# A change to a kernel

A Trainium2 kernel in raw Bass. Each change is traced through the code before it is run; then its result is given, and at the end why.

## The inputs

From the reference program:

~~~python
D_MODEL = 1024
BATCH = 1
SEQ = 256
DEPTH = 2
GRID_W = 64
CTX_LEN = 256
N_MIXERS = 3
Q_BLOCK = 128
ROPE_THETA = 10000.0
NORM_EPS = 1e-6
N_MOD = 6
MLA_HEADS = 8
MLA_Q_LORA = 512
MLA_KV_LORA = 256
MLA_NOPE = 128
MLA_ROPE = 64
MLA_V = 128
CONV_WIDTH = 3
CONV_DIM = D_MODEL
GQA_HEADS = 16
GQA_KV_HEADS = 8
GQA_HEAD_DIM = 128
MOE_GROUPS = 4
MOE_EXPERTS_PER_GROUP = 8
MOE_EXPERTS = MOE_GROUPS * MOE_EXPERTS_PER_GROUP
MOE_TOP_K = 2
MOE_FF = 512
MOE_BLOCK = 128
N_A_LAYERS = DEPTH // 2
N_B_LAYERS = DEPTH - N_A_LAYERS
RMS_EPS = 1e-6
GATED_NORM_EPS = 1e-5
SSM_EXPAND = 2
SSM_D_INNER = SSM_EXPAND * D_MODEL
SSM_HEAD_DIM = 64
SSM_N_HEADS = SSM_D_INNER // SSM_HEAD_DIM
SSM_N_GROUPS = 8
SSM_D_STATE = 128
SSM_CONV = 4
SSM_CHUNK = 128
SSM_CONV_DIM = SSM_D_INNER + 2 * SSM_N_GROUPS * SSM_D_STATE
SSM_IN_DIM = SSM_D_INNER + SSM_CONV_DIM + SSM_N_HEADS
ATT_PATTERNS = ((128, 1), (512, 4), (2048, 16))
ATT_N_GROUPS = len(ATT_PATTERNS)
ATT_HEAD_DIM = 128
def setup_inputs(seed=0):
    out = dict(first_inputs(seed))
    for name, value in second_inputs(seed + 1).items():
        if name != "x":
            out[name + "_2"] = value
    return out
def setup_inputs(seed=0):
    import zlib
    import numpy as np
    out = dict(_drawn_inputs(seed))
    spreads = {}
    factors = {'mla_g_q': 8.0,
     'mla_g_kv': 5.9,
     'a_norm_2': 3.796,
     'ssm_conv_b_2': 4.102,
     'ssm_d_2': 53.328,
     'ssm_norm_2': 5.718,
     'kv_norm_2': 8.0,
     'b_norm_2': 8.0,
     'ffn_norm_2': 5.367}
    for name, (base, spread) in spreads.items():
        noise = np.random.default_rng([zlib.crc32(name.encode()), seed]).standard_normal(out[name].shape)
        drawn = base * np.exp(spread * noise) if base else spread * noise
        out[name] = __import__('jax').numpy.asarray(drawn.astype(out[name].dtype))
    for name, factor in factors.items():
        out[name] = (out[name] * factor).astype(out[name].dtype)
    return out
~~~

## The kernel

This version passes the check below. Parts that the changes do not touch are left out, as marked.

~~~python
import itertools
from contextlib import ExitStack
import numpy as np
import concourse.bass as bass
from concourse import mybir
from concourse.alu_op_type import AluOpType as ALU
F32 = mybir.dt.float32
F32R = mybir.dt.float32r
I32 = mybir.dt.int32
U32 = mybir.dt.uint32
ACT = mybir.ActivationFunctionType
AX = mybir.AxisListType
P = 128
BANK = 512
SLOT = 4096
RING = 6
HALF = SLOT // 2
D = 1024
KD = D // P
SEQ = 256
# ... lines 21 to 24 left out
MLA_NOPE = 128
MLA_ROPE = 64
# ... lines 27 to 37 left out
D_INNER = 2048
HEAD_P = 64
HEADS = D_INNER // HEAD_P
SSM_G = 8
STATE = 128
HG = HEADS // SSM_G
# ... lines 44 to 50 left out
ATT_D = 128
ROPE_DIM = ATT_D // 4
# ... lines 53 to 65 left out
    at, out = 0, {}
# ... lines 67 to 73 left out
    at, out = 0, {}
# ... lines 75 to 84 left out
    def up(self, *key):
        self.n += self.step
        if key:
            self.mark(*key)
        return self.sem, self.step
    def mark(self, *key):
        assert self.known or key not in self.values, key
        assert not self.known or self.values[key] == self.n, key
        self.values[key] = self.n
    def at(self, *key):
        return self.sem, self.values[key] if self.known else 1
# ... lines 96 to 101 left out
        self.engine, self.passed = engine, {}
    def wait_ge(self, sem, value):
        if value > self.passed.get(sem, 0):
            self.passed[sem] = value
            self.engine.wait_ge(sem, value)
# ... lines 107 to 117 left out
        self.tensor, self.size, self.at, self.rounded = tensor, size, 0, rounded
    def take_twins(self, *shape):
        at = self.at
        plain = self.take(*shape)
        self.at = at
# ... lines 123 to 125 left out
    def take(self, *shape, tensor=None):
        n = int(np.prod(shape))
        view = shaped((tensor or self.tensor)[:, self.at:self.at + n], shape)
        self.at += n
        assert self.at <= self.size, (self.at, self.size)
        return view
# ... lines 132 to 138 left out
def across(ap, n, dim=1):
    shape = list(ap.shape)
    return ap.unsqueeze(dim).broadcast_to([*shape[:dim], n, *shape[dim:]])
# ... lines 142 to 146 left out
        self.turn, self.held, self.emptied = 0, set(), [self.first] * len(self.psum)
    def next(self, signal, *key):
        while self.turn in self.held:
            self.turn = (self.turn + 1) % len(self.psum)
        b, self.turn = self.turn, (self.turn + 1) % len(self.psum)
        (before, name), self.emptied[b], self.table[key] = self.emptied[b], (signal, key), b
        return self.psum[b], before.at(*name)
# ... lines 154 to 157 left out
    def of(self, *key):
        return self.psum[self.table[key]]
# ... lines 160 to 162 left out
        self.slots, self.rounded = zip(*[k.twins(f"ring_{i}", [P, SLOT]) for i in range(RING)])
        self.landed = [k.counted(f"ring_landed_{i}", 16) for i in range(RING)]
# ... lines 165 to 167 left out
        self.number, self.half, self.freed = 0, 0, [(self.k.constants, ("constants",))] * RING
        self.halves = {}
# ... lines 170 to 172 left out
        self.halves = {}
    def half_of(self, area):
        return self.slots[area // 2][:, (area % 2) * HALF:(area % 2 + 1) * HALF]
class Chunk:
    def __init__(self, k, name, *pieces, split=True):
        self.k, self.ring, self.name, self.pieces, self.split = k, k.ring, name, pieces, split
        self.size = max(first + int(np.prod(shape)) for shape, first, *_ in pieces)
        self.number = 0
    def fetch(self, e, w):
        ring = self.ring
        self.number = ring.number
        slot = self.number % RING
        signal, key = ring.freed[slot]
        w.wait_ge(*signal.at(*key))
# ... lines 187 to 189 left out
        for shape, first, source, *part in self.pieces:
            view = shaped(ring.slots[slot][:, first:first + int(np.prod(shape))], shape)
            e.dma_start(part[0](view) if part else view, source).then_inc(*ring.landed[slot].up())
        ring.landed[slot].mark(self.name)
    def landed(self):
        return self.ring.landed[self.number % RING].at(self.name)
# ... lines 196 to 200 left out
    def high(self):
        return self.cut(self.ring.rounded, 1)
    def low(self):
        return self.cut(self.ring.rounded)
    def round_scalar(self, e, w):
        ring, n = self.ring, self.size
        w.wait_ge(*self.landed())
        signal, key = self.before
        w.wait_ge(*signal.at(*key))
        e.activation(ring.rounded[(self.number + 1) % RING][:, 0:n].bitcast(F32R), ring.slots[self.number % RING][:, 0:n],
                     ACT.Copy).then_inc(*self.k.act.up("high", self.name))
    def rest_vector(self, e, w):
        ring, slot, n = self.ring, self.number % RING, self.size
        w.wait_ge(*self.k.act.at("high", self.name))
# ... lines 215 to 220 stand in the diff
    def __init__(self, k, name, n_k, source):
        self.k, self.ring, self.name, self.n_k, self.source, self.number = k, k.ring, name, n_k, source, 0
        self.first = name[-1] * n_k
    def view(self):
        return self.ring.half_of(self.area).rearrange("p (k n) -> p k n", k=self.n_k)
    def fetch(self, e, w):
        ring = self.ring
        self.number, ring.half = ring.half, ring.half + 1
        self.area = self.number % (2 * RING)
        signal, key = ring.halves.get(self.area, ring.freed[self.area // 2])
        ring.halves[self.area] = (self.k.pe, ("half free", self.number))
        w.wait_ge(*signal.at(*key))
        e.dma_start(self.view(), self.source).then_inc(*ring.half_landed[self.area].up(self.name))
    def landed(self):
        return self.ring.half_landed[self.area].at(self.name)
class Modulation:
    def __init__(self, k, layer, first, steps, row):
        self.k, self.layer, self.first, self.end, self.row = k, layer, first, first + steps, row
# ... lines 239 to 243 left out
    def step_tensor(self, e, w, at, turn=True):
        k, chunk = self.k, self.chunks[at]
        bank, emptied = k.banks.next(k.act, "mod row", self.layer, at)
        w.wait_ge(*emptied)
        w.wait_ge(*chunk.landed())
# ... lines 249 to 256 left out
    def turn_tensor(self, e, w, at):
        k = self.k
        bank, emptied = k.banks.next(k.dve, "mod part", self.layer, at)
# ... lines 260 to 263 left out
        end.then_inc(*k.pe.up("mod turn", self.layer, at))
    def close_tensor(self, e, w):
        self.turn_tensor(e, w, self.end - 1)
    def step_scalar(self, e, w, at):
        k = self.k
        w.wait_ge(*k.pe.at("mod row", self.layer, at))
        if at - 2 >= self.first:
            w.wait_ge(*k.pe.at("mod turn", self.layer, at - 2))
        bank = k.banks.of("mod row", self.layer, at)
        e.activation(self.row(at), bank[:, :], ACT.Copy).then_inc(*k.act.up("mod row", self.layer, at))
    def step_vector(self, e, w, at):
        k, dve = self.k, self.k.dve
        parts = k.banks.of("mod part", self.layer, at)[:, :].rearrange("p (t j c) -> p t c j", t=4, j=4)[:, :, 0:2, :]
        w.wait_ge(*k.pe.at("mod turn", self.layer, at))
        e.tensor_reduce(k.mod[:, self.layer, 4 * at:4 * at + 4, :], parts, AX.X, ALU.add
                        ).then_inc(*dve.up("mod part", self.layer, at))
    def close_vector(self, e, w):
# ... lines 281 to 286 left out
        for which, (j, norm) in enumerate(((1, "norm_mix"), (4, "norm_ffn"))):
            if tiles.start <= j * KD and (j + 1) * KD <= tiles.stop:
                w.wait_ge(*dve.now())
                e.scalar_tensor_tensor(k.gain[:, self.layer, which, :, :], mod[:, j * KD:(j + 1) * KD, :], 1.0,
                                       along(k.col(norm)[:, self.layer, :], 2), ALU.add, ALU.mult
                                       ).then_inc(*dve.up("gain", self.layer, which))
class Squares:
    def __init__(self, k, name, T, buffers, per=1):
        self.k, self.name, self.T, self.buffers, self.per = k, name, T, buffers, per
    def square_scalar(self, e, w, n, value, ready):
        k = self.k
        w.wait_ge(*ready)
        if n >= 2:
            w.wait_ge(*k.pe.at("sum", self.name, n - 2))
        e.activation(self.buffers[n % 2], value, ACT.Square).then_inc(*k.act.up("square", self.name, n))
    def open_tensor(self, e, w):
        k = self.k
        _, emptied = k.banks.next(k.dve, "mean", self.name)
        k.banks.hold("mean", self.name)
        w.wait_ge(*emptied)
    def tile_tensor(self, e, w, n, final):
        k, buf = self.k, self.buffers[n % 2]
        w.wait_ge(*k.act.at("square", self.name, n))
# ... lines 310 to 314 left out
    def tokens_tensor(self, e, w, n, cols, final):
        k, buf = self.k, self.buffers[n % 2]
        w.wait_ge(*k.act.at("square", self.name, n))
# ... lines 318 to 325 left out
class Kernel:
# ... lines 327 to 333 left out
        self.banks = Banks(self.psum, (self.constants, ("constants",)))
        self.ring = Ring(self)
        self.layout, ncol = column_layout()
        self.row_at, nrow = row_layout()
        self.cols, self.rows = self.sb("cols", [P, ncol]), self.sb("rows", [P, nrow])
        self.mats = self.sb("mats", [P, len(MATS), P])
        self.X = self.sb("residual", [P, KD, SEQ + CTX])
# ... lines 341 to 343 left out
        self.gain = self.sb("gain", [P, 2, 2, KD, 2])
# ... lines 345 to 353 left out
        at = -(-self.nc.sbuf_base // 32) * 32
# ... lines 355 to 358 left out
    def col(self, name):
        at, shape = self.layout[name]
        return shaped(self.cols[:, at:at + int(np.prod(shape))], shape)
    def row(self, name):
        at, n = self.row_at[name]
# ... lines 364 to 380 left out
    def turn(self, e, out, in_, rows=P):
        return e.transpose(out, in_, self.mats[0:rows, 0, 0:rows])
    def product3(self, e, w, out, weights, values, n_k, ready, tiles=None, weights_move=False, start=True, stop=True):
        ends = []
        for n, (a, b) in enumerate(((0, 0), (0, 1), (1, 0))):
            w.wait_ge(*ready[a])
            for k in range(n_k):
                if tiles:
                    w.wait_ge(*tiles(b, k))
                lhs, rhs = (values[b](k), weights[a](k)) if weights_move else (weights[a](k), values[b](k))
                end = e.matmul(out, lhs.bitcast(F32R), rhs.bitcast(F32R), start=start and n == 0 and k == 0,
                               stop=stop and n == 2 and k == n_k - 1)
            ends.append(end)
        return ends
    def linear3_tensor(self, e, w, chunk, tag, first, n, values, n_k, T, empties, tiles=None, after=None):
        pe, (high,), (low,) = self.pe, chunk.high(), chunk.low()
        for t in range(n):
            bank, emptied = self.banks.next(empties(first + t), tag, first + t)
            w.wait_ge(*emptied)
            cols = slice(t * P, (t + 1) * P)
            ends = self.product3(e, w, bank[:, 0:T], (lambda k: high[:, k, cols], lambda k: low[:, k, cols]), values, n_k,
                                 chunk.ready(), tiles)
            if t == n - 1:
                ends[1].then_inc(*pe.up("free", chunk.number + 1))
# ... lines 405 to 409 left out
        bank, emptied = self.banks.next(self.dve, "mean", name)
# ... lines 411 to 433 left out
            e.tensor_tensor(low(k).bitcast(F32R), value(k), high(k), ALU.subtract).then_inc(*self.dve.up(tag, "low", k))
# ... lines 435 to 445 left out
    def modulated_parts_vector(self, e, w, tag, layer, T, high, low):
        halves = [(c, slice(c * SEQ, (c + 1) * SEQ)) for c in range(T // SEQ)]
# ... lines 448 to 460 left out
    def modulated_parts_scalar(self, e, w, tag, layer, T, high):
        for k in range(KD):
            for c in range(T // SEQ):
                cols = slice(c * SEQ, (c + 1) * SEQ)
# ... lines 465 to 468 left out
    def gated_vector(self, e, w, tag, m, T, layer, j):
        out = self.banks.of(tag, m)
        w.wait_ge(*self.pe.at(tag, m))
        for c in range(T // SEQ):
            cols = slice(c * SEQ, (c + 1) * SEQ)
# ... lines 474 to 507 left out
class Mla:
    def __init__(self, k):
        self.k, a, T = k, k.a, SEQ + CTX
        self.T, self.tables = T, k.counted("tables_landed", 16)
        ar = k.arena()
        self.CQ = ar.take(4, SEQ)
        ar.at = 0
        self.S = [ar.take(BANK) for _ in range(2)]
# ... lines 516 to 526 left out
        self.x_parts = (lambda i: x_high[:, i, :]), (lambda i: k.A_rounded[:, i, :])
# ... lines 528 to 542 left out
        for c in range(2):
            pieces, heads = [], slice(4 * c, 4 * c + 4)
# ... lines 545 to 556 left out
        for at in range(3):
# ... lines 558 to 567 left out
        for at in range(7, 12):
# ... lines 569 to 571 left out
    def tensor(self, e, w):
        k, T = self.k, self.T
        pe, act, dve, banks = k.pe, k.act, k.dve, k.banks
        k.mean_tensor(e, w, "mla in", k.A, KD, T, D)
        for at in range(4):
# ... lines 577 to 579 left out
        high, low = self.w_dkv.high(), self.w_dkv.low()
        for m in range(3):
            which, cols = (0, slice(m * P, (m + 1) * P)) if m < 2 else (1, slice(0, P))
            bank, emptied = banks.next(dve if m < 2 else act, "ckv", m)
            w.wait_ge(*emptied)
            ends = k.product3(e, w, bank[:, :], [lambda i, v=v: v[which][:, i, cols] for v in (high, low)], self.x_parts, KD,
# ... lines 586 to 679 left out
    def scalar(self, e, w):
        k, T = self.k, self.T
        pe, act, dve, banks = k.pe, k.act, k.dve, k.banks
        for at, n, view in ((0, SEQ, self.cos), (SEQ, SEQ, self.sin), (2 * SEQ, P, self.rot)):
# ... lines 684 to 688 left out
        for at in range(3):
# ... lines 690 to 709 left out
        scale = float(MLA_NOPE + MLA_ROPE) ** -0.5
# ... lines 711 to 753 left out
        k, T = self.k, self.T
        pe, act, dve, pool, banks = k.pe, k.act, k.dve, k.pool, k.banks
        k.mean_vector(e, w, "mla in", T, NORM_EPS)
        k.root_vector(e, w, "mla in", T)
        for at in range(3):
# ... lines 759 to 772 left out
        for buf, n_k, n, name, gain in ((self.CQ, 4, SEQ, "cq", "g_q"), (self.CKV, 2, T, "ckv", "g_kv")):
# ... lines 774 to 850 left out
class Moe:
    def __init__(self, k, layer, T, cap, before):
        self.k, self.layer, self.T, self.cap, self.before, a = k, layer, T, cap, before, k.a
# ... lines 854 to 860 left out
        ar = k.arena()
        self.table = ar.take(EXPERTS, 2, NT)
        self.column = ar.take(2, NT)
        self.slots, self.zero = ar.take(P), ar.take(P)
# ... lines 865 to 881 left out
        self.both, self.tmp = ar.take(NT, EXPERTS), ar.take(NT, EXPERTS)
# ... lines 883 to 890 left out
        self.gate, self.up = (a[n][layer].rearrange("x (h p j) n -> x p h j n", h=2, p=P) for n in ("moe_w_gate", "moe_w_up"))
# ... lines 892 to 898 left out
        self.key = ("moe", layer)
# ... lines 900 to 912 left out
        for name, cols in (("moe_w_group", slice(0, GROUPS)), ("moe_w_expert", slice(GROUPS, GROUPS + EXPERTS))):
# ... lines 914 to 940 left out
    def gate_up_tensor(self, e, bank, x, n, gate, up):
        cap, ends = self.cap, [None, None]
# ... lines 943 to 966 left out
        k, layer, T, NT, key = self.k, self.layer, self.T, self.NT, self.key
        pe, act, dve, pool, banks = k.pe, k.act, k.dve, k.pool, k.banks
# ... lines 969 to 975 left out
        bank, emptied = banks.next(dve, key, "logits")
# ... lines 977 to 998 left out
        bank, emptied = banks.next(dve, key, "ranks")
# ... lines 1000 to 1081 left out
        k, layer, T, NT, cap, key = self.k, self.layer, self.T, self.NT, self.cap, self.key
        pe, act, dve, banks = k.pe, k.act, k.dve, k.banks
# ... lines 1084 to 1141 left out
        k, layer, T, NT, cap, key = self.k, self.layer, self.T, self.NT, self.cap, self.key
        pe, act, dve, banks = k.pe, k.act, k.dve, k.banks
# ... lines 1144 to 1219 left out
        bank = banks.of(key, "ranks")
# ... lines 1221 to 1284 left out
        k, at = self.k, self.k.X[:, m, 0:self.T]
# ... lines 1286 to 1302 left out
    def more_views(self):
        slots = self.k.ring.slots
# ... lines 1305 to 1317 left out
                                    ).then_inc(self.more["landed"].sem, 16)
                    e.dma_start(self.more_views()[2].rearrange("p (k n) -> p k n", k=KF),
                                self.down[bass.ds(x, 1)].rearrange("x p k n -> p (x k) n")
                                ).then_inc(self.more["landed"].sem, 16)
# ... lines 1322 to 1326 left out
        gate, up, down = (view.rearrange("p (k n) -> p k n", k=n) for view, n in zip(self.more_views(), (KD, KD, KF)))
# ... lines 1328 to 1424 left out
class Conv:
    def __init__(self, k, before):
        self.k, self.before, a = k, before, k.a
        ar = k.arena()
# ... lines 1429 to 1432 left out
        self.w_out = [k.weights(("conv out", n), a["conv_w_out"][0], KD, n * 512, 512) for n in range(2)]
        self.x_parts = k.parts_of_A()
# ... lines 1435 to 1444 left out
        k, T = self.k, SEQ
        act, dve, banks = k.act, k.dve, k.banks
        k.meet(w, self.before)
        for chunk, (part, first) in zip(self.w_in, self.tiles):
# ... lines 1449 to 1460 left out
    def scalar(self, e, w):
        k, T = self.k, SEQ
        pe, act, dve, banks, taps = k.pe, k.act, k.dve, k.banks, k.col("conv_w")
# ... lines 1464 to 1466 left out
        def halve(m):
            w.wait_ge(*dve.at(("conv", 0), m))
            e.activation(self.Z_high[:, m, :].bitcast(F32R), self.Z[:, m, :], ACT.Copy).then_inc(*act.up("z high", m))
        for n, (part, first) in enumerate(self.tiles):
            (self.w_in + self.w_out)[n + 1].round_scalar(e, w)
            for m in range(first, first + 4):
                if part == 1:
                    w.wait_ge(*pe.at(("conv", 1), m))
                    e.activation(self.C[:, m, :], banks.of(("conv", 1), m)[:, 0:T], ACT.Copy).then_inc(*act.up(("conv", 1), m))
# ... lines 1476 to 1488 left out
    def vector(self, e, w):
        k, T = self.k, SEQ
        pe, act, dve, pool, banks, taps = k.pe, k.act, k.dve, k.pool, k.banks, k.col("conv_w")
# ... lines 1492 to 1494 left out
        def halve(m):
            w.wait_ge(*act.at("z high", m))
            e.tensor_tensor(self.Z_low[:, m, :].bitcast(F32R), self.Z[:, m, :], self.Z_high[:, m, :], ALU.subtract
                            ).then_inc(*dve.up("z low", m))
        w.wait_ge(*pool.at("conv pads"))
        for n, (part, first) in enumerate(self.tiles):
# ... lines 1501 to 1532 left out
class Between:
# ... lines 1534 to 1552 left out
    def vector(self, e, w):
        k, gain = self.k, self.k.col("final_1")
# ... lines 1555 to 1564 left out
class Ssm:
    def __init__(self, k, before):
# ... lines 1567 to 1571 left out
        self.pad = SSM_CONV - 1
        self.PB, self.acc = ar.take(4, SEQ + self.pad), ar.take(4, SEQ)
        self.dt, self.acs, self.eacs, self.adt = (ar.take(NC, HEADS) for _ in range(4))
        self.t1, self.t2, self.tail = ar.take(NC, HEADS), ar.take(NC, HEADS), ar.take(HEADS)
# ... lines 1576 to 1585 stand in the diff
        self.w_xbc = [k.weights(("ssm xbc", n), w_in, KD, D_INNER + n * 512, 512) for n in range(8)]
        dt_cols = w_in.rearrange("(k p) n -> p k n", p=P)[:, :, D_INNER + 4096:D_INNER + 4096 + HEADS]
        self.w_dt = Chunk(k, "ssm dt", ((KD, HEADS), 0, dt_cols))
        self.w_out = [k.weights(("ssm out", n), a["ssm_w_out_2"][0], 16, n * 256, 256) for n in range(4)]
        self.squares = Squares(k, "ssm out", SEQ, [k.rstd[:, 0:SEQ], k.rstd[:, SEQ:]])
    def prepare_scalar(self, e, w):
        self.w_xbc[0].round_scalar(e, w)
    def prepare_vector(self, e, w):
        self.w_xbc[0].rest_vector(e, w)
    def by_tokens(self, c):
        return [lambda i, x=x: x(i)[:, c * P:(c + 1) * P] for x in self.x_parts]
# ... lines 1597 to 1600 left out
    def by_head(self, view):
        return view.rearrange("p m (h d) -> p m h d", d=HEAD_P)
    def along_heads(self, row, grp):
        return along(row[:, grp * HG:(grp + 1) * HG].rearrange("p (m h) -> p m h", m=2), HEAD_P)
# ... lines 1605 to 1625 stand in the diff
        w.wait_ge(*emptied)
        w.wait_ge(*k.dve.at("ssm adt"))
        n = self.NC * HEADS
        e.matmul(bank[:, 0:n], k.mat("upto"), self.adt.rearrange("p c h -> p (c h)"), start=True, stop=True)
        e.matmul(bank[:, P:P + HEADS], k.mat("ones"), self.adt[:, 0, :], start=True, stop=True).then_inc(*k.pe.up("ssm sums"))
# ... lines 1631 to 1648 left out
    def scores_tensor(self, e, w, s):
        k = self.k
        grp, c = divmod(s, self.NC)
        cols = slice(c * P, (c + 1) * P)
# ... lines 1653 to 1660 left out
        e.matmul(bank[:, :], k.mat("ones"), self.R[s % 2], start=True, stop=True).then_inc(*k.pe.up("decay", s))
    def z_tensor(self, e, w, s):
# ... lines 1663 to 1670 left out
        for i in range(12 * half, 12 * half + 12):
            (a, b), j = ((0, 0), (0, 1), (1, 0))[i // KD], i % KD
            w.wait_ge(*chunk.ready()[a])
            end = e.matmul(bank[:, :], values[b](j).bitcast(F32R), parts[a][:, j, :].bitcast(F32R), start=i == 0,
                           stop=i == 3 * KD - 1)
            if c == self.NC - 1 and i == 2 * KD - 1:
                end.then_inc(*pe.up("free", chunk.number + 1))
        if half:
            end.then_inc(*pe.up("ssm z", n, c))
            if c == self.NC - 1:
                pe.mark("free", chunk.number)
# ... lines 1682 to 1684 left out
    def sums_of_step_tensor(self, e, w, s):
        k, pe, banks = self.k, self.k.pe, self.k.banks
        grp, c = divmod(s, self.NC)
        bank, emptied = banks.next(k.dve, "diag", s)
        w.wait_ge(*emptied)
        w.wait_ge(*k.pool.at("xc", s))
# ... lines 1691 to 1697 stand in the diff
            bank, emptied = banks.next(k.act, "state", grp)
            w.wait_ge(*emptied)
            w.wait_ge(*k.act.at("bt", grp // 4))
            w.wait_ge(*k.pool.at("xd", grp))
            e.matmul(bank[:, 0:256], self.BT[:, grp * STATE:(grp + 1) * STATE], self.XD, start=True, stop=True
# ... lines 1703 to 1721 left out
    def first_out_tensor(self, e, w, tiles, final):
        k, pe, chunk = self.k, self.k.pe, self.w_out[0]
        parts, values = (chunk.high()[0], chunk.low()[0]), self.y_parts()
        for m in range(2):
# ... lines 1726 to 1730 left out
            ends = []
            for n, (a, b) in enumerate(((0, 0), (0, 1), (1, 0))):
                w.wait_ge(*chunk.ready()[a])
# ... lines 1734 to 1738 left out
            if final:
                if m == 1:
                    ends[1].then_inc(*pe.up("free", chunk.number + 1))
                ends[2].then_inc(*pe.up("ssm out", m))
                k.banks.drop("ssm out", m)
        if final:
            pe.mark("free", chunk.number)
    def tensor(self, e, w):
        k, T = self.k, SEQ
        pe, act, dve = k.pe, k.act, k.dve
        k.meet(w, self.before)
        for n, chunk in enumerate(self.w_xbc):
            k.linear3_tensor(e, w, chunk, "ssm xbc", 4 * n, 4, self.x_parts, KD, T, lambda m: act,
# ... lines 1752 to 1757 stand in the diff
                self.xs_tensor(e, w, n - 1)
        self.bt_tensor(e, w)
        self.scores_tensor(e, w, 0)
# ... lines 1761 to 1783 left out
    def scalar(self, e, w):
# ... lines 1785 to 1793 left out
        def xs(q, c):
            w.wait_ge(*pe.at("xs", q, c))
            e.activation(self.of_pair(q, c), banks.of("xs", q, c)[:, :].rearrange("p (m d) -> p m d", m=4), ACT.Copy
                         ).then_inc(*act.up("xs", q, c))
        w.wait_ge(*pool.at("ssm pads"))
        for m in range(32):
            if m % 4 == 0:
                for chunk in self.next_chunks(m // 4):
# ... lines 1802 to 1812 stand in the diff
                w.wait_ge(*dve.at("ssm sums"))
                e.activation(self.tail, self.tail, ACT.Exp).then_inc(*act.up("tail"))
                e.activation(self.eacs, self.acs, ACT.Exp).then_inc(*act.up("eacs"))
            if m >= 4:
# ... lines 1817 to 1819 left out
            e.activation(self.PB[:, m % 4, self.pad:], banks.of("ssm xbc", m)[:, 0:T], ACT.Copy
                         ).then_inc(*act.up("ssm xbc", m))
            w.wait_ge(*act.now())
            e.activation(self.acc[:, m % 4, :], self.PB[:, m % 4, 0:T], ACT.Copy, scale=taps[:, m, 0:1]
# ... lines 1824 to 1828 left out
        for q in range(2):
            w.wait_ge(*pe.at("bt", q))
            e.activation(self.BT[:, q * 512:(q + 1) * 512], banks.of("bt", q)[:, :], ACT.Copy).then_inc(*act.up("bt", q))
        def scores(s):
# ... lines 1833 to 1835 left out
            e.activation(self.CB[s % 2], banks.of("cb", s)[:, 0:P], ACT.Copy).then_inc(*act.up("cb", s))
            w.wait_ge(*dve.at("decay", s))
            e.activation(self.E[s % 2], self.E[s % 2], ACT.Exp).then_inc(*act.up("decay", s))
# ... lines 1839 to 1843 left out
        def square(n):
            for c in range(NC):
                w.wait_ge(*(pool if n < 3 else dve).at("gated", n, c))
                for j in range(2):
                    if n or c:
# ... lines 1849 to 1854 stand in the diff
            e.activation(ss, ss, ACT.Sqrt).then_inc(*act.up("ssm root", n))
        scores(0)
        for s in range(self.steps):
            if s + 1 < self.steps:
                scores(s + 1)
# ... lines 1860 to 1868 stand in the diff
                    w.wait_ge(*pe.at("off", grp - 1))
                e.activation(self.PREV, banks.of("state", grp)[:, 0:256], ACT.Copy).then_inc(*act.up("state", grp))
# ... lines 1871 to 1876 stand in the diff
            for m in (2 * n - 2, 2 * n - 1):
                if m >= 0:
                    self.squares.square_scalar(e, w, m, k.X[:, m, 0:T], dve.at("ssm out", m))
        self.then.prepare_scalar(e, w)
        for m in (6, 7):
            self.squares.square_scalar(e, w, m, k.X[:, m, 0:T], dve.at("ssm out", m))
# ... lines 1883 to 1891 left out
    def scale(self, e, w, engine, n):
# ... lines 1893 to 1897 left out
    def vector(self, e, w):
        k, NC, T = self.k, self.NC, SEQ
        pe, act, dve, pool, banks = k.pe, k.act, k.dve, k.pool, k.banks
        dt, t1, t2, adt, acs = self.dt, self.t1, self.t2, self.adt, self.acs
# ... lines 1902 to 1932 left out
        def cumulated():
            bank = banks.of("ssm sums")
            w.wait_ge(*pe.at("ssm sums"))
            e.tensor_copy(acs.rearrange("p c h -> p (c h)"), bank[:, 0:NC * HEADS]).then_inc(*dve.up())
            tt(self.tail, bank[:, P:P + HEADS], acs[:, 0, :], ALU.subtract, "ssm sums")
        taps = k.col("ssm_conv_w")
        for m in range(32):
            if m % 4 == 0:
                for chunk in self.next_chunks(m // 4):
                    chunk.rest_vector(e, w)
            buf = self.acc[:, m % 4, :]
            w.wait_ge(*act.at("ssm tap", m))
            for j in range(1, SSM_CONV):
                if j > 1:
                    w.wait_ge(*dve.now())
# ... lines 1948 to 1958 stand in the diff
        def decay(s):
            grp, c = divmod(s, NC)
            if s >= 2:
                w.wait_ge(*pe.at("diag", s - 2))
            w.wait_ge(*pe.at("decay", s))
# ... lines 1964 to 1978 stand in the diff
            w.wait_ge(*pool.at("skip", s))
            w.wait_ge(*pe.at("diag", s))
            e.tensor_tensor(y, banks.of("diag", s)[:, 0:256].rearrange("p (m d) -> p m d", m=2), y, ALU.add
                            ).then_inc(*dve.up("diag", s))
            if c:
# ... lines 1984 to 1986 left out
                for h in range(HG):
                    head, y1 = grp * HG + h, y[:, h // 2, h % 2 * HEAD_P:(h % 2 + 1) * HEAD_P]
                    end = e.scalar_tensor_tensor(y1, banks.of("off", grp)[:, h * HEAD_P:(h + 1) * HEAD_P],
# ... lines 1990 to 1992 left out
        def mean(n):
            ss = self.ss[:, :, 2 * n:2 * n + 2]
            w.wait_ge(*act.at("ssm square", n, NC - 1, 1))
            e.tensor_scalar(ss, ss, 1.0 / 256.0, GATED_EPS, ALU.mult, ALU.add).then_inc(*dve.up("ssm mean", n))
        def invert(n):
            ss = self.ss[:, :, 2 * n:2 * n + 2]
            w.wait_ge(*act.at("ssm root", n))
            e.reciprocal(ss, ss).then_inc(*dve.up("ssm norm", n))
        gain = k.col("ssm_norm")
        highs, lows = self.y_parts()
        def part(n):
            for q in (2 * n, 2 * n + 1):
# ... lines 2005 to 2014 stand in the diff
                dve.mark("ssm y", q)
        decay(0)
        weigh(0)
        for s in range(self.steps):
            if s + 1 < self.steps:
                decay(s + 1)
# ... lines 2021 to 2028 stand in the diff
        self.gate(e, w, dve, 3)
        mean(3)
        invert(3)
        w.wait_ge(*dve.now())
        self.scale(e, w, dve, 3)
        part(3)
        for n in range(4):
            if n < 3:
                self.w_out[n + 1].rest_vector(e, w)
# ... lines 2038 to 2044 left out
    def gpsimd(self, e, w):
# ... lines 2046 to 2050 left out
        def ramp(s):
            grp, c = divmod(s, NC)
            if s >= 2:
                w.wait_ge(*pe.at("decay", s - 2))
# ... lines 2055 to 2057 left out
        def values(s):
# ... lines 2059 to 2064 left out
            if c == 0:
# ... lines 2066 to 2069 left out
                e.tensor_tensor(self.by_head(self.XD), xc, self.along_heads(self.tail, grp), ALU.mult).then_inc(*pool.up("xd", grp))
            e.tensor_tensor(x, x, self.along_heads(k.row("d_skip"), grp), ALU.mult).then_inc(*pool.up("skip", s))
        def masked(s):
            w.wait_ge(*act.at("cb", s))
            if s >= 2:
                w.wait_ge(*dve.at("weighted", s - 2))
            e.tensor_tensor(self.CB_masked[s % 2], self.CB[s % 2], upto, ALU.mult).then_inc(*pool.up("masked", s))
# ... lines 2077 to 2094 left out
class Ffn:
# ... lines 2096 to 2117 left out
    def tensor(self, e, w):
# ... lines 2119 to 2121 left out
        for n, chunk in enumerate(self.w_up):
            parts = chunk.high(), chunk.low()
            for t in range(2):
                bank, emptied = banks.next(act, key, "up", 2 * n + t)
                w.wait_ge(*emptied)
                for j in range(2):
                    weights = [lambda i, v=v: v[j][:, i, t * P:(t + 1) * P] for v in parts]
                    ends = k.product3(e, w, bank[:, j * T:(j + 1) * T], weights, self.x_parts, KD, chunk.ready(),
                                      k.norm_tiles(key))
                if t == 1:
                    ends[1].then_inc(*pe.up("free", chunk.number + 1))
                ends[2].then_inc(*pe.up(key, "up", 2 * n + t))
# ... lines 2134 to 2139 left out
        for n, (chunk, (first, n_k)) in enumerate(zip(self.w_down, self.down)):
            (high,), (low,), final = chunk.high(), chunk.low(), n + 1 == len(self.down)
            for m in range(KD):
# ... lines 2143 to 2145 left out
                ends = k.product3(e, w, outs[m][:, 0:T], weights, values, n_k, chunk.ready(), h_ready, start=n == 0, stop=final)
                if m == KD - 1:
                    ends[1].then_inc(*pe.up("free", chunk.number + 1))
                    ends[2].then_inc(*pe.up("free", chunk.number))
                    if final:
                        pe.mark(key, "out", m)
                elif final:
                    ends[2].then_inc(*pe.up(key, "out", m))
# ... lines 2154 to 2159 left out
    def scalar(self, e, w):
# ... lines 2161 to 2164 left out
        def make_h(m):
# ... lines 2166 to 2169 left out
            e.activation(self.H_high[:, m, :].bitcast(F32R), self.H[:, m, :], ACT.Copy).then_inc(*act.up(key, "h high", m))
# ... lines 2171 to 2238 left out
class Dilated:
    def __init__(self, k, before):
# ... lines 2241 to 2251 left out
        plain, rounded = (x.rearrange("p k t -> p (k t)") for x in (k.A, k.A_rounded))
# ... lines 2253 to 2265 left out
        scale = float(ATT_D) ** -0.5
# ... lines 2267 to 2286 left out
    def tensor(self, e, w):
# ... lines 2288 to 2298 left out
        def heads(n, last):
# ... lines 2300 to 2303 left out
            for j in range(2):
                cols = slice((t + j) * P, (t + j + 1) * P)
                ends = k.product3(e, w, bank[:, j * T:(j + 1) * T], (lambda i: high[:, i, cols], lambda i: low[:, i, cols]),
# ... lines 2307 to 2314 left out
        def tokens(chunk, cols, dst_at):
            (high,), (low,), n = chunk.high(), chunk.low(), cols.stop - cols.start
            for c in range(2):
                bank, emptied = banks.next(act, "att v", dst_at, c)
                w.wait_ge(*emptied)
                ends = k.product3(e, w, bank[:, 0:n], (lambda i: high[:, i, cols], lambda i: low[:, i, cols]),
                                  [lambda i, x=x: x(i)[:, c * P:(c + 1) * P] for x in self.k_parts], KD, chunk.ready(),
                                  weights_move=True)
# ... lines 2323 to 2439 left out
    def vector(self, e, w):
        k, T, R = self.k, SEQ, ROPE_DIM
# ... lines 2442 to 2466 left out
        def softmax(h, q):
# ... lines 2468 to 2470 left out
            for first, count in self.score_banks(q):
                lo, size = first * n, count * n
# ... lines 2473 to 2482 left out
        def values(h, q):
            out, cols = banks.of("att o", h, q)[:, 0:P], slice(q * P, (q + 1) * P)
# ... lines 2485 to 2507 left out
class Finish:
# ... lines 2509 to 2520 left out
    def vector(self, e, w):
        k, gain = self.k, self.k.col("final_2")
# ... lines 2523 to 2613 left out
def _vectors(v):
# ... lines 2615 to 2625 left out
    cols = np.concatenate([parts[n].reshape(P, -1) for n in column_layout()[0]], axis=1)
# ... lines 2627 to 2651 left out
~~~

## The check

Each version is built for the chip and then run in the instruction-level simulator with its race detector on. The run must end, and the outputs must be finite and agree with the reference within bounds. A version can fail by a data race, a semaphore race, a deadlock, NaN or inf, wrong values, a read of memory that it has not written, or a refusal by the build. The simulator fills memory that was never written with NaN and refuses most reads of bytes that still belong to an earlier tile. The race detector takes semaphore waits and drains, with what follows from them, as order. Queue order serves between TensorE's matmuls and transposes, except in the row-tile case below; on another engine it does not order a compute instruction's write after an earlier compute instruction's read, whatever the distance. It also counts as data races, when nothing orders them, two engines on one PSUM bank and 32-partition quadrant, reads included; two matmuls from different row tiles of one tiling mode into one bank and quadrant; and two Pool instructions in which different Q7 cores both read or both write the same 16 partitions, the cores being counted from each operand's start partition. A wait on an engine's compute instruction covers its earlier compute instructions. Most reads of SBUF or PSUM bytes last written under another tensor's name are refused, padding included.

## Change 1, to the kernel above

~~~diff
--- before.py
+++ after.py
@@ -215,6 +215,23 @@
         e.tensor_tensor(ring.rounded[slot][:, 0:n].bitcast(F32R), ring.slots[slot][:, 0:n],
                         ring.rounded[(self.number + 1) % RING][:, 0:n], ALU.subtract
                         ).then_inc(*self.k.dve.up("low", self.name))
+    def round_piece_scalar(self, e, w, q):
+        ring, cols = self.ring, slice(q * self.size // 4, (q + 1) * self.size // 4)
+        w.wait_ge(*self.landed())
+        signal, key = self.before
+        w.wait_ge(*signal.at(*key))
+        e.activation(ring.rounded[(self.number + 1) % RING][:, cols].bitcast(F32R), ring.slots[self.number % RING][:, cols],
+                     ACT.Copy).then_inc(*self.k.act.up("high", self.name, q))
+        if q == 3:
+            self.k.act.mark("high", self.name)
+    def rest_piece_vector(self, e, w, q):
+        ring, slot, cols = self.ring, self.number % RING, slice(q * self.size // 4, (q + 1) * self.size // 4)
+        w.wait_ge(*self.k.act.at("high", self.name, q))
+        e.tensor_tensor(ring.rounded[slot][:, cols].bitcast(F32R), ring.slots[slot][:, cols],
+                        ring.rounded[(self.number + 1) % RING][:, cols], ALU.subtract
+                        ).then_inc(*self.k.dve.up("low", self.name, q))
+        if q == 3:
+            self.k.dve.mark("low", self.name)
     def ready(self):
         return self.k.act.at("high", self.name), self.k.dve.at("low", self.name)
 class Half:
@@ -1576,10 +1593,12 @@
         self.neg_a, self.ss = ar.take(HEADS), ar.take(NC, SSM_G)
         self.BT = self.PB.rearrange("p a b -> p (a b)")[:, 0:SSM_G * STATE]
         idle = lambda n: k.X[:, 2 * n:2 * n + 2, SEQ:]
-        self.R, self.E = [idle(0), idle(1)], [idle(2), idle(3)]
-        self.CB, self.CB_masked = [ar.take(P), ar.take(P)], [ar.take(P), ar.take(P)]
-        self.XC, self.XD = [ar.take(2, P), ar.take(2, P)], ar.take(2, P)
+        halves = lambda m: k.X[:, m, SEQ:].rearrange("p (a t) -> p a t", a=2)
+        self.R, self.E = [idle(0), idle(1)], [ar.take(HG, P), ar.take(HG, P)]
+        self.CB, self.CB_masked = ([halves(m)[:, n, :] for n in range(2)] for m in (4, 5))
+        self.XC, self.XD = [halves(6), halves(7)], ar.take(2, P)
         self.PREV, self.squared = ar.take(2 * P), [ar.take(2, P), ar.take(2, P)]
+        self.by_heads = ar.take(SEQ)
         self.x_parts = k.parts_of_A()
         w_in = a["ssm_w_in_2"][0]
         self.w_z = [k.weights(("ssm z", n), w_in, KD, n * 512, 512) for n in range(4)]
@@ -1605,21 +1624,28 @@
     def y_parts(self):
         return (lambda i: self.XBC_rounded[:, i, :]), (lambda i: self.Z_low[:, :, i * P:(i + 1) * P])
     def y_ready(self, part, i):
-        return self.k.dve.at("ssm y low" if part else "ssm y high", i)
+        return self.k.dve.at("ssm y low", i) if part else self.k.act.at("ssm y high", i)
     def sync(self, e, w):
         for chunk in self.w_xbc[:1] + [self.w_dt] + self.w_xbc[1:] + self.w_z + self.w_out:
             chunk.fetch(e, w)
     def dt_tensor(self, e, w):
         k, pe = self.k, self.k.pe
+        bank, emptied = k.banks.next(k.act, "ssm dt heads")
+        w.wait_ge(*emptied)
+        (high,), (low,) = self.w_dt.high(), self.w_dt.low()
+        ends = k.product3(e, w, bank[0:HEADS, 0:SEQ], (lambda i: high[:, i, :], lambda i: low[:, i, :]), self.x_parts, KD,
+                          self.w_dt.ready())
+        ends[1].then_inc(*pe.up("free", self.w_dt.number + 1))
+        ends[2].then_inc(*pe.up("ssm dt heads"))
+        pe.mark("free", self.w_dt.number)
+    def dt_turn_tensor(self, e, w):
+        k = self.k
         bank, emptied = k.banks.next(k.dve, "ssm dt")
         w.wait_ge(*emptied)
-        (high,), (low,) = self.w_dt.high(), self.w_dt.low()
+        w.wait_ge(*k.act.at("ssm dt heads"))
         for c in range(self.NC):
-            ends = k.product3(e, w, bank[:, c * HEADS:(c + 1) * HEADS], (lambda i: high[:, i, :], lambda i: low[:, i, :]),
-                              self.by_tokens(c), KD, self.w_dt.ready(), weights_move=True)
-        ends[1].then_inc(*pe.up("free", self.w_dt.number + 1))
-        ends[2].then_inc(*pe.up("ssm dt"))
-        pe.mark("free", self.w_dt.number)
+            end = k.turn(e, bank[:, c * HEADS:(c + 1) * HEADS], self.by_heads[0:HEADS, c * P:(c + 1) * P], HEADS)
+        end.then_inc(*k.pe.up("ssm dt"))
     def sums_tensor(self, e, w):
         k = self.k
         bank, emptied = k.banks.next(k.dve, "ssm sums")
@@ -1691,7 +1717,7 @@
         w.wait_ge(*k.dve.at("weighted", s))
         for h in range(HG):
             m, cols = h // 2, slice(h % 2 * HEAD_P, (h % 2 + 1) * HEAD_P)
-            end = e.matmul(bank[:, h * HEAD_P:(h + 1) * HEAD_P], self.E[s % 2][:, m, h % 2 * P:(h % 2 + 1) * P],
+            end = e.matmul(bank[:, h * HEAD_P:(h + 1) * HEAD_P], self.E[s % 2][:, h, :],
                            self.XC[s % 2][:, m, cols], start=True, stop=True)
         end.then_inc(*pe.up("diag", s))
         if c == 0:
@@ -1752,6 +1778,8 @@
                              k.norm_tiles("ssm x") if n == 0 else None)
             if n == 0:
                 self.dt_tensor(e, w)
+            if n == 1:
+                self.dt_turn_tensor(e, w)
             if n == 4:
                 self.sums_tensor(e, w)
             if 1 <= n <= 4:
@@ -1802,11 +1830,15 @@
                     chunk.round_scalar(e, w)
             if m in (8, 9, 12, 13, 16, 17, 20, 21):
                 xs(m // 4 - 2, m % 4)
-            if m == 10:
+            if m == 4:
+                w.wait_ge(*pe.at("ssm dt heads"))
+                e.activation(self.by_heads[0:HEADS, :], banks.of("ssm dt heads")[0:HEADS, 0:T], ACT.Copy
+                             ).then_inc(*act.up("ssm dt heads"))
+            if m == 13:
                 w.wait_ge(*dve.at("ssm abs"))
                 e.activation(self.t1, self.t1, ACT.Exp, scale=-1.0).then_inc(*act.up("ssm exp"))
                 e.activation(self.neg_a, k.row("a_log"), ACT.Exp).then_inc(*act.up("ssm a"))
-            if m == 14:
+            if m == 16:
                 w.wait_ge(*dve.at("ssm one"))
                 e.activation(self.acs, self.t2, ACT.Ln).then_inc(*act.up("ssm log"))
             if m == 26:
@@ -1849,6 +1881,13 @@
                         w.wait_ge(*act.at("ssm square", *((n, 0) if c else (n - 1, 1)), j))
                     e.activation(self.squared[j], self.of_group(2 * n + j, c), ACT.Square,
                                  accum_out=self.ss[:, c, 2 * n + j:2 * n + j + 1]).then_inc(*act.up("ssm square", n, c, j))
+        gain, highs = k.col("ssm_norm"), self.y_parts()[0]
+        def high(n):
+            for q in (2 * n, 2 * n + 1):
+                w.wait_ge(*pe.at("ssm y", q))
+                for i in (2 * q, 2 * q + 1):
+                    e.activation(highs(i).bitcast(F32R), banks.of("ssm y", q)[:, i % 2 * T:(i % 2 + 1) * T], ACT.Copy,
+                                 scale=gain[:, i:i + 1]).then_inc(*act.up("ssm y high", i))
         def root(n):
             ss = self.ss[:, :, 2 * n:2 * n + 2]
             w.wait_ge(*dve.at("ssm mean", n))
@@ -1860,9 +1899,8 @@
             grp, c = divmod(s, NC)
             if s >= 4:
                 n = s // 4 - 1
-                (z, square, root, lambda n: None)[s % 4](n)
-            if s % 4 == 0:
-                (self.w_z[1:] + self.w_out[:1])[s // 4].round_scalar(e, w)
+                (z, square, root, high)[s % 4](n)
+            (self.w_z[1:] + self.w_out[:1])[s // 4].round_piece_scalar(e, w, s % 4)
             if c == 0:
                 w.wait_ge(*pe.at("state", grp))
                 if grp:
@@ -1871,6 +1909,7 @@
         z(3)
         square(3)
         root(3)
+        high(3)
         for n in range(4):
             if n:
                 self.w_out[n].round_scalar(e, w)
@@ -1948,11 +1987,11 @@
                 e.scalar_tensor_tensor(buf, self.PB[:, m % 4, j:j + T], taps[:, m, j:j + 1], buf, ALU.mult, ALU.add
                                        ).then_inc(*dve.up())
             dve.mark("ssm taps", m)
-            if m == 7:
+            if m == 9:
                 raw_dt()
-            if m == 11:
+            if m == 13:
                 correction()
-            if m == 15:
+            if m == 16:
                 softplus()
             if m == 23:
                 cumulated()
@@ -1964,15 +2003,14 @@
             w.wait_ge(*dve.at("ssm sums"))
             for h in range(HG):
                 head = grp * HG + h
-                end = e.tensor_scalar(self.E[s % 2][:, h // 2, h % 2 * P:(h % 2 + 1) * P],
-                                      banks.of("decay", s)[:, h * P:(h + 1) * P], acs[:, c, head:head + 1], 0.0,
-                                      ALU.subtract, ALU.min)
+                end = e.tensor_scalar(self.E[s % 2][:, h, :], banks.of("decay", s)[:, h * P:(h + 1) * P],
+                                      acs[:, c, head:head + 1], 0.0, ALU.subtract, ALU.min)
             end.then_inc(*dve.up("decay", s))
         def weigh(s):
-            e4 = self.E[s % 2].rearrange("p m (h t) -> p m h t", h=2)
+            e4 = self.E[s % 2]
             w.wait_ge(*act.at("decay", s))
             w.wait_ge(*pool.at("masked", s))
-            e.tensor_tensor(e4, e4, across(across(self.CB_masked[s % 2], 2), 2), ALU.mult).then_inc(*dve.up("weighted", s))
+            e.tensor_tensor(e4, e4, across(self.CB_masked[s % 2], HG), ALU.mult).then_inc(*dve.up("weighted", s))
         def add(s):
             grp, c = divmod(s, NC)
             y = self.of_group(grp, c)
@@ -2005,10 +2043,7 @@
                 w.wait_ge(*pe.at("ssm y", q))
                 out = banks.of("ssm y", q)
                 for i in (2 * q, 2 * q + 1):
-                    e.tensor_scalar(highs(i).bitcast(F32R), out[:, i % 2 * T:(i % 2 + 1) * T], gain[:, i:i + 1], None, ALU.mult
-                                    ).then_inc(*dve.up("ssm y high", i))
-                for i in (2 * q, 2 * q + 1):
-                    w.wait_ge(*dve.at("ssm y high", i))
+                    w.wait_ge(*act.at("ssm y high", 2 * q + 1))
                     e.scalar_tensor_tensor(lows(i).bitcast(F32R), out[:, i % 2 * T:(i % 2 + 1) * T].rearrange("p (c t) -> p c t", c=NC),
                                            gain[:, i:i + 1], highs(i).rearrange("p (c t) -> p c t", c=NC), ALU.mult, ALU.subtract
                                            ).then_inc(*dve.up("ssm y low", i))
@@ -2021,8 +2056,7 @@
             add(s)
             if s + 1 < self.steps:
                 weigh(s + 1)
-            if s % 4 == 0:
-                (self.w_z[1:] + self.w_out[:1])[s // 4].rest_vector(e, w)
+            (self.w_z[1:] + self.w_out[:1])[s // 4].rest_piece_vector(e, w, s % 4)
             if s >= 4:
                 n = s // 4 - 1
                 (lambda n: None, mean, invert, part)[s % 4](n)
~~~

### Trace

1. The hunks, in order.
 - `Chunk`: `round_piece_scalar` and `rest_piece_vector`, quarter slices of a ring slot, keys `("high", name, q)` and `("low", name, q)`.
 - `Ssm.__init__`: E moves from X tiles 4-7 into the arena. CB, CB_masked and XC move into X tiles 4-7, columns SEQ on. `by_heads` is new.
 - `y_ready`: the high part is now signalled by ScalarE.
 - `dt_tensor`: computed by heads into `[0:32, 0:256]`. `dt_turn_tensor` transposes.
 - Diag matmul: E is indexed by `h`.
 - `tensor`: the turn is issued after n == 1.
 - `scalar`: the copy at m == 4, Exp at 13, Ln at 16, `high(n)`, pieces every step.
 - `vector`: raw_dt, correction and softplus at m = 9, 13, 16; E views; `part` loses its high writes; pieces every step.

2. Pieces. There are 8 groups times 2 token blocks, so 16 steps; s//4 gives w_z[1], w_z[2], w_z[3], w_out[0]. Each size is 8*512 = 16*256 = 4096, so the quarters are 0:1024 up to 3072:4096. Does a piece read bytes already rewritten under the twin name? `rest_piece_vector` with q=0 rewrites `ring.rounded[slot][:, 0:1024]`; `round_piece_scalar` with q=1 reads `ring.slots` 1024:2048, still the DMA's bytes. The quarters are disjoint. The destination slot number+1 is guarded by `self.before`, waited on each time. The subtraction waits for `("high", name, q)`. `mark` at q == 3 gives `ready()` the last count, which covers the earlier three.

3. Readiness moves later. w_z[1] was complete at step 0 and now is at step 3. Which step needs it? `z(n)` on ScalarE runs at s = 4n+4, and `z_tensor(s)` splits chunk n into two blocks and two halves, so four steps: chunk 1 fits steps 4 to 7. For z_tensor(4), ScalarE step 3 runs scores(4), then piece 3; VectorE step 3 runs decay(4), add(3), weigh(4), piece 3. Those need PE decay 4 and diag 3, which fit steps up to 3. The tensor loop itself is in left-out lines, so its exact placement stays unseen.

4. X views. `halves(4)` is `[P, 2, 128]`; CB is its two planes, and tile 5 gives CB_masked. XC is tiles 6 and 7, each `[P, 2, 128]`, the old `take(2, P)` shape. R keeps tiles 0-3. Does anything overlap? Tiles 4, 5, 6, 7 are disjoint and only columns 256 on are used; residual updates and squares use `0:T`. Writers precede readers: ScalarE Copy for CB, Pool for the mask after `act.at("cb", s)`, Pool for XC before the diag matmul's wait for `pool.at("xc", s)`. The parity waits go with the steps, not the addresses, and stand.

5. Arena: E adds 1024 floats and by_heads 256; CB, CB_masked and XC return 512 + 512. Net growth is 256 floats, 1 KiB per partition. The total cannot be formed because takes and the size are left out.

6. E layout. `take(HG, P)` is `[P, 4, 128]`. decay writes `[:, h, :]` from bank columns h*128, Exp runs in place, and `across(CB_masked, HG)` gives `[P, 4, 128]`. The matmul takes `[:, h, :]` for head h. The old index h//2, h%2*128 is the same flat position, so values agree.

7. dt product. lhsT is `high[:, i, :]` `[128, 32]`, rhs `x_parts(i)`, which `linear3_tensor` already sends to `bank[:, 0:T]`, so N = 256. The output `[0:32, 0:256]` fits one bank. Its `ready` and both `free` signals remain. The normalised x tiles were waited for by the n == 0 product on the same queue.

8. dt turn. ScalarE at m == 4 waits for PE `ssm dt heads` and writes `by_heads[0:32, :]`. PE waits for that, then turns `[32, 128]` into `[128, 32]` twice, columns 0:32 and 32:64, with a 32x32 identity. Both use row tile 0 in one bank, a fresh one after its `emptied` wait. The fp32 path is legal. The layout matches the old token-by-head result.

9. Does m == 4 on ScalarE cycle with PE? Slots: xbc0 0,1; dt 2,3; xbc1 4,5; xbc2 6,7. Rounding xbc2 needs slots 0,1, freed before dt. The dt heads product needs nothing of m = 4. PE then waits for ScalarE after xbc 7. Taking heads as the fifth bank, xbc 4-7 take the next four, dt the tenth take; its reuse comes eight takes later, around xs(1, 1), after xbc 11. raw_dt at VectorE m = 9 needs only xbc 9, so the bank empties.

10. The softplus chain. VectorE m=9 gives abs; ScalarE m=13 waits for it and does Exp before tap 13; VectorE m=13 corrects after tap 13. ScalarE m=16 waits for `ssm one`, does Ln, then tap 16; softplus follows on VectorE. `sums_tensor` waits for `ssm adt` after xbc 16-19 are issued, cumulated is at 23, and the tail Exp at 26. No wait points backwards.

11. The high parts. `high(n)` waits for PE `("ssm y", q)` and writes XBC_rounded tiles 2q, 2q+1, whose tokens that transpose has read. VectorE waits for `act.at("ssm y high", 2q+1)` before reading the bank, which covers 2q. So the two engines never read that bank together, the collision the Trainium skill's PSUM page warns of. `dve.mark("ssm y", q)` comes after both reads, so the emptied signal also covers ScalarE. The scale is a `[P, 1]` operand, as with the taps. low = product - high stays near exact.

12. Can ScalarE block at s = 7? It does scores(8), high(0), then piece 3 of w_z[2]. high(0) needs PE ssm y 0 and 1, which need Pool's scale after invert(0) at VectorE step 6. If PE turned y only after z_tensor(8), a cycle would form with piece 3. The matching `part(0)` at VectorE step 7 suggests step 7, but the call is in left-out lines, and nothing printed shows the cycle. For step 15 the same question concerns `first_out_tensor` and w_out[0]; also unseen.

13. Weighing. No printed line gives an unordered access, a bad shape or a name mismatch. The riskiest new access is ScalarE reading and overwriting around the `ssm y` bank; `w.wait_ge(*act.at("ssm y high", 2 * q + 1))` and the PE wait close it. What remains is the unseen placement in the PE loop, a possible deadlock, and 1 KiB of arena. The forecast is a pass.

Verdict before the run: it passes the check (chance of passing: 77 in 100).

### Result

The version passed the check. It also gave the right result on a Trainium2 chip.

## Why change 1 passed

A near version failed with a data race:

~~~text
PsumBankConflict: PSUM bank conflict (core 0): DVE READ(bank_2) and the earlier Activation READ(bank_2) both use PSUM bank 2, partitions 0-31, and nothing orders them: the earlier instruction is Activation instruction #722 and engine DVE is only synchronized with Activation instructions through #721.
Prior Instruction I-15597 : ACT Activation out=[dt.float32r@arena_rounded_56_set+7424:[[17504, 128], [1, 256]]] in=[dt.float32@bank_2_set+256:[[512, 128], [1, 256]], 0, dt.float32@cols_set+363:[[674, 128], [1, 1]], 0] func=ActivationFunctionType.Copy  update:S[scalar_done]++1
[cut]
~~~

From that version to this one:

~~~diff
--- before.py
+++ after.py
@@ -2044,5 +2044,5 @@
                 out = banks.of("ssm y", q)
                 for i in (2 * q, 2 * q + 1):
-                    w.wait_ge(*act.at("ssm y high", i))
+                    w.wait_ge(*act.at("ssm y high", 2 * q + 1))
                     e.scalar_tensor_tensor(lows(i).bitcast(F32R), out[:, i % 2 * T:(i % 2 + 1) * T].rearrange("p (c t) -> p c t", c=NC),
                                            gain[:, i:i + 1], highs(i).rearrange("p (c t) -> p c t", c=NC), ALU.mult, ALU.subtract
~~~

The change moves the high parts of y from VectorE to ScalarE, so two engines now read each `ssm y` bank. ScalarE's `high(n)` issues two activations per `q`, for `i` = 2q and 2q+1, both out of `banks.of("ssm y", q)`. VectorE's `part(n)` then reads the same bank for the low parts. The line that keeps them apart is `w.wait_ge(*act.at("ssm y high", 2 * q + 1))`: it stands before each VectorE read and names the later activation, and a wait on an engine's compute instruction covers its earlier compute instructions.

The near version waited for `act.at("ssm y high", i)`. At `i` = 2q that orders VectorE only after the first activation, while the second may still be reading columns 256 to 511 of the same bank. The message shows exactly this: the prior instruction reads `bank_2_set+256`, DVE is "only synchronized with Activation instructions through #721", and the unordered one is #722. The columns differ, but the bank and partitions do not.

The deciding rule is in the check's text and the message, and the Trainium skill's PSUM page agrees: two engines on one bank and quadrant collide, read against read included, whatever the columns. Before the change VectorE alone read this bank for both parts, so its own queue had no second engine to meet.

The trace in hindsight. The forecast was right. Step 11 decided it: it names the wait for 2q+1, says it covers 2q, and concludes the two engines never read the bank together, which is what the near version's message confirms. Step 9 says of the dt turn's bank that "its reuse comes eight takes later", a count that rests on the number of banks and on the takes of `xs_tensor`, both in left-out lines. Steps 3 and 12 rested on left-out lines of the PE loop, so the order there was assumed. The pass settles for the simulator that no cycle forms at steps 7 or 15 and that the extra 256 floats per partition fit; the chip run also ended with the right result.

To carry over. When a second engine starts reading a PSUM bank that one engine used to read alone, make the first read of whichever engine reads later wait for the other engine's last access to that whole bank, not for the access that produced its own columns.
